# A change to a kernel

A Trainium2 kernel in raw Bass. Each change is traced through the code before it is run; then its result is given, and at the end why.

## The inputs

From the reference program:

~~~python
D_MODEL = 1024
BATCH = 1
SEQ = 1024
DEPTH = 1
N_META = 16
GRID_W = 64
BRANCH_W = D_MODEL // 2
D_MIX = 3 * BRANCH_W
NORM_EPS = 1e-6
NA_HD = 64
NA_HEADS = BRANCH_W // NA_HD
WIN_R = 8
WIN_C = 16
GLA_HEADS = 4
GLA_DV = BRANCH_W // GLA_HEADS
GLA_DK = GLA_DV // 2
GLA_KW = GLA_HEADS * GLA_DK
GLA_LR = 16
GLA_NORMALIZER = 16.0
GLA_CHUNK = 64
GLA_NORM_EPS = 1e-5
RW_N = 64
RW_HEADS = BRANCH_W // RW_N
RW_W_LORA = 64
RW_A_LORA = 64
RW_V_LORA = 32
RW_GN_EPS = 64e-5
CONV_W = 3
NA_COLS = 4 * BRANCH_W
GLA_COLS = 2 * GLA_KW + 2 * BRANCH_W + 2 * GLA_LR
RW_SHIFT_COLS = 3 * BRANCH_W + 2 * RW_W_LORA + 2 * RW_A_LORA
RW_COLS = RW_SHIFT_COLS + BRANCH_W
P_IN = NA_COLS + GLA_COLS + RW_COLS
_first_inputs = first_inputs
_narrow_inputs = first_inputs
DEPTH_2 = 2
N_MIXERS = 2
HEAD_DIM = 64
N_Q_HEADS = D_MODEL // HEAD_DIM
N_KV_HEADS = N_Q_HEADS // 4
GQA_GROUP = N_Q_HEADS // N_KV_HEADS
WINDOW = 128
BLOCK = 128
ROT_DIM = HEAD_DIM // 4
ROPE_THETA = 500000.0
def setup_inputs(seed=0):
    out = dict(first_inputs(seed))
    for name, value in second_inputs(seed + 1).items():
        if name != "x":
            out[name + "_2"] = value
    return out
def setup_inputs(seed=0):
    import zlib
    import numpy as np
    out = dict(_drawn_inputs(seed))
    spreads = {}
    factors = {'attn_sink_2': 64.0, 'lru_b_rgate_2': 55.421, 'lru_b_igate_2': 33.595}
    for name, (base, spread) in spreads.items():
        noise = np.random.default_rng([zlib.crc32(name.encode()), seed]).standard_normal(out[name].shape)
        drawn = base * np.exp(spread * noise) if base else spread * noise
        out[name] = __import__('jax').numpy.asarray(drawn.astype(out[name].dtype))
    for name, factor in factors.items():
        out[name] = (out[name] * factor).astype(out[name].dtype)
    return out
~~~

## The kernel

This version passes the check below. Parts that the changes do not touch are left out, as marked.

~~~python
from contextlib import ExitStack, contextmanager
import numpy as np
import concourse.bass as bass
from concourse import mybir
F32 = mybir.dt.float32
I32 = mybir.dt.int32
U32 = mybir.dt.uint32
ALU = mybir.AluOpType
ACT = mybir.ActivationFunctionType
AX = mybir.AxisListType
P = 128
D = 1024
KD = D // P
SEQ = 1024
META = 16
CH = 64
# ... lines 17 to 20 left out
NC = SEQ // CH
# ... lines 22 to 27 left out
HALF = (slice(0, 64), slice(64, 128))
# ... lines 29 to 36 left out
NE, FF, CAP = 16, 1024, 128
# ... lines 38 to 42 left out
        self.sem, self.n = sem, 0
    def up(self, by=1):
        self.n += by
        return self.sem, by
# ... lines 47 to 64 left out
    def sem(self, name):
        t = Tally(self.ctx.enter_context(self.nc.semaphore(f"{name}_{self.number}")))
        self.tallies.append(t)
        return t
# ... lines 69 to 82 left out
        st = Stage(k, sb, ctx)
        yield st
        st.restart()
def constants(k, sb):
# ... lines 87 to 93 left out
    def keep_where(ap, cols, base, col, part):
        gp.wait_ge(*done.now())
        gp.affine_select(out=ap, in_=ap, compare_op=ALU.is_ge, fill=0.0, base=base, pattern=[[col, cols]],
                         channel_multiplier=part).then_inc(*done.up())
# ... lines 98 to 113 left out
def block_one_norm(k, c, ps, io, hnT, sb):
    nc = k.nc
    with stage(k, sb) as st:
# ... lines 117 to 128 left out
        def sync(sp):
# ... lines 130 to 135 left out
            for i, at in enumerate((2 * BW, BW)):
                sp.dma_start(k.first[i][:, :, :], w3[:, :, at:at + P]).then_inc(*k.first_in[i].up(16))
# ... lines 138 to 157 left out
        def vector(ve):
            ve.memset(eps[:, :], 1e-6).then_inc(*eps_set.up())
            ve.wait_ge(g_in.sem, 16)
            for k in range(1, n + 2):
# ... lines 162 to 166 left out
                if k >= 2:
                    u, r = (k - 2) % 4, rows[k - 2]
                    ve.wait_ge(turned.sem, k - 1)
                    for half in range(2):
                        part = ps[2 * u + half][:, 0:512].rearrange("p (b t) -> p b t", b=4)[:, :, 0:r]
                        g = gcol[:, 4 * half:4 * half + 4].unsqueeze(2).broadcast_to([P, 4, r])
                        ve.tensor_tensor(hnT[:, 4 * half:4 * half + 4, col[k - 2]], part, g,
# ... lines 174 to 206 left out
def attention_branch(k, c, ps, io, hnT, mix, sb):
    nc = k.nc
    with stage(k, sb) as st:
# ... lines 210 to 248 left out
        V, K, Q, G = range(4)
# ... lines 250 to 255 left out
        at = {}
        for b, (kind, p) in enumerate(blocks):
            at[kind, p] = (b, sum(len(span_of[x]) for x, _ in blocks[:b]))
        turns_before = lambda s: 5 * sum(s > at[K, p][1] for p in range(NP))
# ... lines 260 to 265 left out
        def turn_bank(p, i):
            return ps[6 + (at[K, p][1] + 1 + 5 * p + i) % 2]
        def spans_done(b):
            kind, p = blocks[b]
            return at[kind, p][1] + len(span_of[kind])
# ... lines 271 to 283 left out
        def setup_gpsimd(gp):
            def select(ap, base, part, h, r, q):
                gp.wait_ge(*mask_built.now())
                gp.affine_select(out=ap, in_=ap, compare_op=ALU.is_ge, fill=NEG, base=base,
                                 pattern=[[0, h], [r, 4], [q, ap.shape[3]]], channel_multiplier=part).then_inc(*mask_built.up())
# ... lines 289 to 368 left out
        def span_free(pe, s):
            for p in range(NP):
                i = s - at[K, p][1] - 1
# ... lines 372 to 376 left out
        def project_tensor(pe, kind, p, lo, hi):
            b, s = at[kind, p]
# ... lines 379 to 391 left out
        def turn_tensor(pe, p, i):
            pe.wait_ge(*taken(at[V, p][1] + 2))
            if i < 2:
                pe.wait_ge(*taken(at[K, p][1] + i - 1))
# ... lines 396 to 401 left out
        def fill_tensor(pe, t, part):
            p = t // STEPS
            if p == NP - 1:
                lo = 2 * (t % STEPS) + part
                project_tensor(pe, G, p, lo, lo + 1)
                return
            lo = 8 * (t % STEPS) + 4 * part
            if lo < 24:
                project_tensor(pe, V, p + 1, lo, lo + 4)
            elif lo < 48:
# ... lines 412 to 417 left out
        def scores_tensor(pe, t):
            if t % STEPS == 0:
                pe.wait_ge(*taken(at[Q, t // STEPS][1] + 1))
# ... lines 421 to 475 left out
        def span_scalar(ac, kind, p, j):
            s = at[kind, p][1] + j
# ... lines 478 to 485 left out
            elif kind == K:
# ... lines 487 to 516 left out
        def gate_scalar(ac, p):
            for j in range(2):
                s = at[G, p][1] + j
# ... lines 520 to 558 left out
        def gate_vector(ve, p):
            for j in range(2):
                s = slice(512 * j, 512 * j + 512)
                ve.wait_ge(sig.sem, 2 * p + j + 1)
                ve.tensor_tensor(gate[:, p, s], bank_of(at[G, p][1] + j)[:, :], gate[:, p, s], ALU.mult).then_inc(*gated.up())
# ... lines 564 to 623 left out
def keep_masks(st, gp, done):
# ... lines 625 to 627 left out
    for d, at in ((0, 0), (1, CH - 1)):
        gp.memset(keep[:, d, :].rearrange("p (c t) -> p c t", t=CH)[:, :, at:at + 1], 0.0).then_inc(*done.up())
# ... lines 630 to 643 left out
def gla_branch(k, c, ps, io, hnT, mix, sb):
    nc = k.nc
    with stage(k, sb) as st:
# ... lines 647 to 650 left out
        gd, up = st.sb("gla_gd", [48, COLS]), st.sb("gla_up", [48, 2 * P])
# ... lines 652 to 658 left out
        S = [st.sb(f"gla_state{d}", [P, NC + 2, P]) for d in range(2)]
# ... lines 660 to 672 left out
        units = [("gd", 0, j, 0) for j in range(3)] + [("v", 0, j, 0) for j in range(2)]
        units += [("low", 0, j, d) for j in range(3) for d in range(2)]
        units += [("v", 0, j, 0) for j in range(2, 5)] + [("k", 0, j, 0) for j in range(3)] + [("q", 0, j, 0) for j in range(2)]
        units += [("low", 1, j, d) for j in range(3) for d in range(2)] + [("v", 1, j, 0) for j in range(5)]
        units += [("k", 1, j, 0) for j in range(3)] + [("q", 1, j, 0) for j in range(2)]
        units += [("sum", 0, j, h) for j in range(2) for h in range(2)]
        units += [("gate", p, j, h) for p in range(2) for h in range(2) for j in range(2)]
        units += [("sum", 1, j, h) for j in range(2) for h in range(2)]
        number = {name: u for u, name in enumerate(units)}
# ... lines 682 to 685 left out
        def claim(pe, *name):
            u = number[name]
            before = sum(reads(units[x]) for x in range(u % 3, u, 3))
# ... lines 689 to 694 left out
        def emptied_by(*name):
            u = number[name]
            return emptied[u % 3].sem, sum(reads(units[x]) for x in range(u % 3, u + 1, 3))
# ... lines 698 to 1031 left out
        def decay_vector(ve, p, j):
            n, first = len(chunks_of(j)), chunks_of(j)[0]
            for d in range(2):
                at = (1, NC)[d] if j == 0 else first + 1 - 2 * d
                ve.wait_ge(outer.sem, 2 * (5 * p + j) + d + 1)
                ve.wait_ge(ended.sem, 3 * p + 3)
                ve.tensor_tensor(S[d][:, at:at + n, :], ps[5 + d][:, 0:n * P].rearrange("p (c v) -> p c v", v=P),
# ... lines 1039 to 1129 left out
def rwkv_branch(k, c, ps, io, hnT, mix, sb):
    nc = k.nc
    with stage(k, sb) as st:
        PAIRS, GROUPS, FULL = 4, 5, 4
# ... lines 1134 to 1144 left out
        S, eps = st.sb("rw_state", [P, 2, CH]), st.sb("rw_eps", [P, 1])
        m_sc = [st.sb(f"rw_mask{d}", [P, P]) for d in range(2)]
        m_inv = [st.sb(f"rw_mask_inv{x}", [P, CH]) for x in range(2)]
        eye = st.sb("rw_eye", [P, CH])
        w3 = w_blocks(io["w_in"][0])
        s0 = slice(M0, COLS)
        g, small_in, small_done = st.sem("rw_setup"), st.sem("rw_small_in"), st.sem("rw_small_done")
        w_in = [st.sem(f"rw_w_in{i}") for i in range(3)]
        projected, copied, mixed_in, ranked, lora, tanhed = (st.sem(n) for n in (
            "projected", "raw_copied", "convolved", "low_rank", "lora", "tanhed"))
        padded, summed, excluded, grown, first_grown, ended, alpha_k, alpha_meta = (st.sem(n) for n in (
            "padded", "summed", "excluded", "grown", "first_grown", "ended", "alpha_k", "alpha_meta"))
        squared, totalled, capped, rooted, keyed, scaled_r, built = (st.sem(n) for n in (
            "squared", "totalled", "capped", "rooted", "keyed", "scaled_r", "kb_ar_built"))
        mixed_k, bonus_in, bonused, bonus_out, sig, gated = (st.sem(n) for n in (
            "mixed_k", "bonus_in", "bonus_summed", "bonus_out", "sigmoid", "gated"))
        scored, masked, p0_first, p0_made, inv_masked, eyed = (st.sem(n) for n in (
# ... lines 1162 to 1167 stand in the diff
        akv_made, akv_copied, w_made, w_copied, u_made, u0_copied, u1_copied = (st.sem(n) for n in (
            "akv_made", "akv_copied", "w_made", "w_copied", "u_made", "u0_copied", "u1_copied"))
        qp_first, q_made, p_made, ds_made, q_ready, p_ready, ds_ready = (st.sem(n) for n in (
            "qp_first", "q_made", "p_made", "ds_made", "q_ready", "p_ready", "ds_ready"))
        stepped, state, y_added = st.sem("stepped"), st.sem("state"), st.sem("y_added")
        n_sum, n_cent, n_sq, n_var, n_root, n_chain, n_done = (st.sem(n) for n in (
            "gn_sum", "gn_centred", "gn_squared", "gn_var", "gn_root", "gn_chain", "gn_done"))
        mix_out = st.sem("mix_out")
        class Lane:
            def __init__(self, G):
                t, n = work[G % 2], 1 if G % GROUPS == 0 else FULL
                self.G, self.n, self.p, self.q = G, n, G // GROUPS, G % GROUPS
                self.first = [0, 0] if self.q == 0 else [1 + FULL * (self.q - 1), 1 + NC - FULL * self.q]
                self.F = FULL * self.p + self.q - 1
                self.bank = ps[3 * (G % 2):3 * (G % 2) + 3]
                self.SC = t[:, 0:4 * n * P].rearrange("p (d h c t) -> p d h c t", d=2, h=2, t=P)
                self.KBT = t[:, 2048:2048 + 4 * n * CH].rearrange("p (h d c t) -> p h d c t", d=2, h=2, t=CH)
                self.VU = t[:, 3072:3072 + 4 * n * CH].rearrange("p (d h c t) -> p d h c t", d=2, h=2, t=CH)
                part = lambda i: t[:, 4096 + 512 * i:4096 + 512 * i + 2 * n * CH]
                tall = lambda i: part(i).rearrange("p (h c t) -> p h c t", h=2, t=CH)
                flat = lambda i: part(i).rearrange("p (d c t) -> p d c t", d=2, t=CH)
# ... lines 1189 to 1199 stand in the diff
                return slice(self.first[d], self.first[d] + self.n)
        K_ = lambda d: HALF[d]
        B_ = lambda d: HALF[1 - d]
        slot_k = lambda d: slice(CH * d, CH * d + CH)
        slot_b = lambda d: slice(CH - CH * d, 2 * CH - CH * d)
        sa, sr = slice(0, CH), slice(CH, 2 * CH)
        def temps(p):
            z, x = work[p % 2], work[1 - p % 2]
            return ([z[:, COLS * i:COLS * i + COLS] for i in range(4)], z[:, 4 * COLS:5 * COLS + 2], x[:, 0:COLS + 2],
                    [x[:, COLS + 2 + COLS * i:2 * COLS + 2 + COLS * i] for i in range(3)],
                    x[:, 4 * COLS + 2:4 * COLS + 2 + SEQ])
        def norm_tmp(p, i):
            return work[(p + 1) % 2][:, COLS + 512 * i:COLS + 512 * i + 512]
        keep = keep_masks(st, nc.gpsimd, g)
        def spans_done(p, block):
# ... lines 1215 to 1219 left out
        def setup_gpsimd(gp):
            def select(ap, n, base, col, part):
                gp.wait_ge(*g.now())
                gp.affine_select(out=ap, in_=ap, compare_op=ALU.is_ge, fill=0.0, base=base, pattern=[[col, n]],
                                 channel_multiplier=part).then_inc(*g.up())
# ... lines 1225 to 1259 left out
        def group_gpsimd(gp, G):
            L = Lane(G)
            gp.wait_ge(masked.sem, 4 * G + 4)
            for d in range(2):
                gp.tensor_tensor(L.TT[B_(d)], L.SC[B_(d), d, :, :, sa],
                                 eye[B_(d), :].unsqueeze(1).unsqueeze(1).broadcast_to([CH, 2, L.n, CH]),
# ... lines 1266 to 1341 left out
        def r_tensor(pe, p, j, lo=0, hi=KD):
            if lo == 0:
                if p == 0:
                    pe.wait_ge(copied.sem, 4 + j)
                elif j == 0:
                    pe.wait_ge(p_ready.sem, GROUPS * p)
                elif j == 1:
# ... lines 1349 to 1384 left out
        def scores_tensor(pe, G, d):
            L = Lane(G)
            if d == 0:
# ... lines 1388 to 1391 left out
                elif L.q == 1:
# ... lines 1393 to 1404 left out
        def powers_tensor(pe, G, second):
# ... lines 1406 to 1408 left out
            elif L.q >= 2:
                pe.wait_ge(q_ready.sem, 2 * (G - 1))
            for i in range(L.n):
                for h, d in (((1, 0), (0, 1)) if second else ((0, 0), (1, 1))):
                    x = pe.matmul(L.tall(2)[B_(d), h, i, :], AR[d][HALF[h], L.first[d] + i, sa],
                                  KB[d][HALF[h], L.first[d] + i, slot_b(d)])
            x.then_inc(*(p0_made if second else p0_first).up())
        def a_tensor(pe, G):
            L = Lane(G)
            pe.wait_ge(inv_masked.sem, G + 1)
            for i in range(L.n):
                for d in range(2):
                    x = pe.matmul(L.tall(2)[B_(d), :, i, :], AR[d][:, L.first[d] + i, sa], c["ident"][:, :])
# ... lines 1422 to 1430 left out
        def v_turn_tensor(pe, G):
            L = Lane(G)
            pe.wait_ge(a_copied.sem, G + 1)
            for i in range(L.n):
                for d in range(2):
                    at = CH * (L.first[d] + i)
                    x = pe.matmul(L.tall(2)[K_(d), :, i, :], v[:, at:at + CH], c["ident"][:, :])
            x.then_inc(*v_turned.up())
        def m0_t(L, d, h, i):
            return L.SC[B_(d), d, h, i, sa]
        def power(L, e, d, h, i):
            return L.M[e % 2][B_(d), h, i, :]
        def power_t(L, e, d, h, i):
            return m0_t(L, d, h, i) if e == 0 else L.MT[e][B_(d), h, i, :]
        def square_wait(pe, G, e):
            if e == 0:
                pe.wait_ge(inv_masked.sem, G + 1)
                pe.wait_ge(kb_copied.sem, 2 * G + 2)
                return
            pe.wait_ge(m_copied.sem, 5 * G + e)
            if e == 5:
                pe.wait_ge(m5_second.sem, G + 1)
            elif e == 1:
                pe.wait_ge(mt1_first.sem, G + 1)
                pe.wait_ge(mt1_copied.sem, G + 1)
            else:
                pe.wait_ge(mt_copied.sem, 3 * G + e - 1)
                if e > 2:
                    pe.wait_ge(mt_second.sem, 2 * G + e - 2)
        def square_unit(pe, L, e, h, i, side):
            for d in range(2):
                x = pe.matmul(L.tall(0)[side(d), h, i, :], power_t(L, e, d, h, i), power(L, e, d, h, i))
            return x
        def square_t_unit(pe, L, e, h, i, side):
            for d in range(2):
                x = pe.matmul(L.tall(1)[side(d), h, i, :], power(L, e, d, h, i), power_t(L, e, d, h, i))
            return x
        def inverse_wait(pe, G, e):
            if e == 1:
                pe.wait_ge(eyed.sem, 2 * G + 2)
                pe.wait_ge(akv_copied.sem, G + 1)
            else:
                pe.wait_ge(tt_added.sem, 5 * G + e - 1)
        def inverse_unit(pe, L, e, h, i):
            for d in range(2):
                x = pe.matmul(L.tall(2)[B_(d), h, i, :], power(L, e, d, h, i), L.TT[B_(d), h, i, :])
            return x
        def squares_tensor(pe, G, e):
            L = Lane(G)
            square_wait(pe, G, e)
            for h, i in L.units():
                x = square_unit(pe, L, e, h, i, B_)
# ... lines 1483 to 1488 stand in the diff
            for h, i in L.units():
                x = square_unit(pe, L, e, h, i, B_)
            x.then_inc(*m_made.up())
        def inverse_tensor(pe, G, e):
            L = Lane(G)
            inverse_wait(pe, G, e)
            for h, i in L.units():
                x = inverse_unit(pe, L, e, h, i)
            x.then_inc(*tt_made.up())
        def first_level_tensor(pe, G):
            L = Lane(G)
            square_tensor(pe, G, 1)
            for h, i in L.units():
                x = square_t_unit(pe, L, 1, h, i, B_)
            x.then_inc(*mt_made.up())
            inverse_tensor(pe, G, 1)
        def level_tensor(pe, G, e):
            squares_tensor(pe, G, e)
            if e:
                inverse_tensor(pe, G, e)
        def fourth_level_tensor(pe, G):
            L = Lane(G)
            square_wait(pe, G, 4)
            inverse_wait(pe, G, 4)
            for h, i in L.units():
                x = square_unit(pe, L, 4, h, i, K_)
                y = inverse_unit(pe, L, 4, h, i)
            x.then_inc(*m_made.up())
            y.then_inc(*tt_made.up())
        def last_level_tensor(pe, G):
            square_wait(pe, G, 5)
            inverse_tensor(pe, G, 5)
        def akv_unit(pe, L, h, i):
            for d in range(2):
                x = pe.matmul(L.tall(2)[B_(d), h, i, :], L.SC[K_(d), d, h, i, sa], L.VU[K_(d), d, h, i, :])
            return x
        def akv_tensor(pe, G):
            L = Lane(G)
            pe.wait_ge(v_copied.sem, 2 * G + 2)
            for h, i in L.units():
                x = akv_unit(pe, L, h, i)
            x.then_inc(*akv_made.up())
        def last_level_and_akv_tensor(pe, G):
            L, N = Lane(G - 1), Lane(G)
            square_wait(pe, G - 1, 5)
            inverse_wait(pe, G - 1, 5)
            pe.wait_ge(v_copied.sem, 2 * G + 2)
            old, new = L.units(), N.units()
            for u in range(len(new)):
                if u < len(old):
                    x = inverse_unit(pe, L, 5, *old[u])
                    if u == len(old) - 1:
                        x.then_inc(*tt_made.up())
                x = akv_unit(pe, N, *new[u])
            x.then_inc(*akv_made.up())
        def wu_unit(pe, L, b, h, i):
            for d in range(2):
                x = pe.matmul(L.tall(b)[K_(d), h, i, :], L.TT[B_(d), h, i, :], (L.aT, L.AKV)[b][B_(d), h, i, :])
            return x
        def wu_tensor(pe, G):
            L = Lane(G)
            pe.wait_ge(tt_added.sem, 5 * G + 5)
            for b, made in ((0, w_made), (1, u_made)):
                for h, i in L.units():
                    x = wu_unit(pe, L, b, h, i)
                x.then_inc(*made.up())
        def first_level_and_wu_tensor(pe, G):
            L, N = Lane(G - 1), Lane(G)
            old, new = L.units(), N.units()
            square_tensor(pe, G, 1)
            pe.wait_ge(tt_added.sem, 5 * (G - 1) + 5)
            for u in range(len(new)):
                x = square_t_unit(pe, N, 1, *new[u], B_)
                if u == len(new) - 1:
                    x.then_inc(*mt_made.up())
# ... lines 1564 to 1567 left out
            inverse_wait(pe, G, 1)
            for u in range(len(new)):
                x = inverse_unit(pe, N, 1, *new[u])
                if u == len(new) - 1:
                    x.then_inc(*tt_made.up())
# ... lines 1573 to 1576 left out
        def qpd_tensor(pe, G):
# ... lines 1578 to 1580 left out
            for second, (q_pairs, p_pairs) in enumerate(((across, along), (along, across))):
                if second:
                    pe.wait_ge(qp_first.sem, G + 1)
                for i in range(L.n):
                    for d, h in q_pairs:
                        q = pe.matmul(L.flat(2)[HALF[h], d, i, :], L.W[B_(d), h, i, :], L.SC[B_(d), d, h, i, sr])
                    for d, h in p_pairs:
                        x = pe.matmul(L.flat(0)[HALF[h], d, i, :], L.W[B_(d), h, i, :], L.KBT[B_(d), h, d, i, :])
# ... lines 1589 to 1613 left out
        s_bank = ps[6][:, 0:2 * CH].rearrange("p (d t) -> p d t", d=2)
        def chain_tensor(pe, G, i):
            L = Lane(G)
            if i == 0:
                pe.wait_ge(q_ready.sem, 2 * G + 2)
                pe.wait_ge(p_ready.sem, G + 1)
                pe.wait_ge(state.sem, states(G - 1, 3))
                pe.wait_ge(y_added.sem, 4 * L.F + 2)
            else:
                pe.wait_ge(state.sem, states(G, i - 1))
            at = (i, L.n - 1 - i)
            for d in range(2):
                for h in range(2):
                    pe.matmul(s_bank[HALF[h], d, :], L.P1[HALF[h], d, at[d], :], S[HALF[h], d, :])
                    x = pe.matmul(y_bank[HALF[1 - h], d, at[d], :], S[HALF[h], d, :], L.Q[HALF[h], d, at[d], :])
            x.then_inc(*stepped.up())
# ... lines 1630 to 1636 stand in the diff
                if new:
                    lora_tensor(pe, p, range(6, 12))
                chain_tensor(pe, G - 1, 1)
                fourth_level_tensor(pe, G)
                chain_tensor(pe, G - 1, 2)
            if new:
                k_tensor(pe, p, 0)
            if old:
                chain_tensor(pe, G - 1, 3)
                last_level_tensor(pe, G)
            if new:
                k_tensor(pe, p, 1)
            if old:
                wu_tensor(pe, G)
            if new:
# ... lines 1652 to 1654 left out
            elif new:
# ... lines 1656 to 1676 left out
        def tensor(pe):
            for i in range(2):
                block_tensor(pe, i, ps[3 * i:3 * i + 3], enumerate(SPANS))
            for p in range(PAIRS):
# ... lines 1681 to 1693 left out
                for q in range(GROUPS):
                    G = GROUPS * p + q
                    level_tensor(pe, G, 0)
                    if q:
                        last_level_and_akv_tensor(pe, G)
                        first_level_and_wu_tensor(pe, G)
                    else:
                        gate_tensor(pe, p, 11, 12)
                        akv_tensor(pe, G)
                        gate_tensor(pe, p, 12, 13)
                        first_level_tensor(pe, G)
                        gate_tensor(pe, p, 13, 15)
                    level_tensor(pe, G, 2)
                    if q:
                        qpd_tensor(pe, G - 1)
                    else:
# ... lines 1710 to 1718 stand in the diff
                    scores_tensor(pe, G + 1, 1)
                    powers_tensor(pe, G + 1, True)
                    if q >= 2:
                        chain_tensor(pe, G - 1, 1)
                    fourth_level_tensor(pe, G)
                    if q >= 2:
                        chain_tensor(pe, G - 1, 2)
                    a_tensor(pe, G + 1)
                    kb_tensor(pe, G + 1)
                    if q >= 2:
                        chain_tensor(pe, G - 1, 3)
                    v_turn_tensor(pe, G + 1)
            between_tensor(pe, PAIRS)
        def copy_raw(ac, raw, bank, first, counted):
            for j, (col, n) in enumerate(SPANS):
                ac.wait_ge(projected.sem, first + j + 1)
                ac.activation(raw[:, 1 + col:1 + col + n], bank[j][:, 0:n], ACT.Copy).then_inc(*counted.up())
        def lora_scalar(ac, p):
            bank, (sig0, _, sig1, _) = Lane(GROUPS * p).bank, temps(p)[0]
            for i in range(12):
# ... lines 1739 to 1744 left out
                elif j == 0:
# ... lines 1746 to 1756 left out
            ends, out = by_chunk(csum), dec[p % 2][d]
            if d == 0:
                ac.activation(out[:, :], ends[:, :, CH - 1], ACT.Exp, scale=-DECAY).then_inc(*ended.up())
            else:
                ac.activation(out[:, 0:1], ends[:, 0:1, CH - 1], ACT.Exp, scale=-DECAY).then_inc(*ended.up())
                ac.activation(out[:, 1:], ends[:, 1:, 0], ACT.Exp, scale=-DECAY).then_inc(*ended.up())
        def alpha_scalar(ac, p, d):
            excl, col = temps(p)[0][2 * d], slice(p, p + 1)
            ac.wait_ge(excluded.sem, 2 * p + d + 1)
            ac.activation(AR[d][:, :, sa], by_chunk(excl), ACT.Exp, scale=-DECAY).then_inc(*first_grown.up())
            ac.wait_ge(first_grown.sem, 2 * p + d + 1)
            ac.wait_ge(lora.sem, 12 * p + 12)
            ac.wait_ge(alpha_meta.sem, 2 * p + 2)
            ac.activation(by_chunk(excl), KB[d][:, :, slot_b(d)], ACT.Identity, bias=vec["one_k_a"][:, col],
                          scale=vec["k_a"][:, col]).then_inc(*alpha_k.up())
# ... lines 1772 to 1784 stand in the diff
                ac.activation(L.MT[e][B_(0)], L.tall(1)[K_(0)], ACT.Copy).then_inc(*(mt1_first if e == 1 else mt_copied).up())
        def front_scalar(ac, G):
            L = Lane(G)
            ac.wait_ge(a_turned.sem, G + 1)
            ac.activation(L.aT, L.tall(2), ACT.Copy).then_inc(*a_copied.up())
            ac.wait_ge(kb_turned.sem, G + 1)
            for h in range(2):
                ac.activation(L.KBT[:, h], L.flat(h), ACT.Copy).then_inc(*kb_copied.up())
            ac.wait_ge(v_turned.sem, G + 1)
            for d in range(2):
                ac.activation(L.VU[K_(d), d], L.tall(2)[K_(d)], ACT.Copy).then_inc(*v_copied.up())
        def akv_scalar(ac, G):
            L = Lane(G)
            ac.wait_ge(akv_made.sem, G + 1)
            if G >= 2:
                ac.wait_ge(state.sem, states(G - 2, 3))
            ac.activation(L.AKV, L.tall(2), ACT.Copy).then_inc(*akv_copied.up())
        def wu_scalar(ac, G):
            L = Lane(G)
            ac.wait_ge(w_made.sem, G + 1)
            for d in range(2):
                ac.activation(L.W[B_(d)], L.tall(0)[K_(d)], ACT.Copy).then_inc(*w_copied.up())
            ac.wait_ge(u_made.sem, G + 1)
            ac.activation(L.VU[B_(0), 0], L.tall(1)[K_(0)], ACT.Copy).then_inc(*u0_copied.up())
        def norm_root_scalar(ac, p):
            for i in range(2):
                t = norm_tmp(p, i)
                ac.wait_ge(n_var.sem, 2 * p + i + 1)
                ac.activation(t, ps[6 + i][:, :], ACT.Ln, bias=eps[:, 0:1], scale=1.0 / CH).then_inc(*n_root.up())
                ac.wait_ge(*n_root.now())
                ac.activation(t, t, ACT.Exp, scale=-0.5).then_inc(*n_root.up())
        def between_scalar(ac, p):
            G, old, new = GROUPS * p - 1, p > 0, p < PAIRS
            if new:
                _, raw_z, raw_x, (kx, kk, nrm), _ = temps(p)
# ... lines 1820 to 1826 stand in the diff
                lora_scalar(ac, p)
            if old:
                m_scalar(ac, G, 5)
            if old and new:
                ac.preload_act_table_set("natural_log_exp_and_others")
                grow_scalar(ac, p, 0)
            if old:
                wu_scalar(ac, G)
            if new:
                copy_raw(ac, raw_z, zb, spans_done(p, 0) - 3, copied)
            if new and not old:
                lora_scalar(ac, p)
                ac.preload_act_table_set("natural_log_exp_and_others")
                grow_scalar(ac, p, 0)
            if new:
                grow_scalar(ac, p, 1)
# ... lines 1843 to 1870 left out
        def scalar(ac):
# ... lines 1872 to 1878 left out
            for p in range(PAIRS):
                between_scalar(ac, p)
                front_scalar(ac, GROUPS * p)
                gate_scalar(ac, p, 0)
                for q in range(GROUPS):
                    G = GROUPS * p + q
                    m_scalar(ac, G, 1)
                    mt_scalar(ac, G, 1)
                    akv_scalar(ac, G)
                    m_scalar(ac, G, 2)
                    mt_scalar(ac, G, 2)
                    if q:
                        wu_scalar(ac, G - 1)
                    m_scalar(ac, G, 3)
                    mt_scalar(ac, G, 3)
                    if q == 0:
                        gate_scalar(ac, p, 1)
# ... lines 1896 to 1902 stand in the diff
        def convolve(ve, out, blk, raw, copies):
            tap = lambda i: conv[:, i, blk:blk + 1]
            ve.wait_ge(copied.sem, copies)
            ve.tensor_scalar(out[:, s0], raw[:, 1 + M0:1 + COLS], tap(1), None, ALU.mult).then_inc(*mixed_in.up())
            ve.wait_ge(*mixed_in.now())
            ve.scalar_tensor_tensor(out[:, s0], raw[:, M0:COLS], tap(0), out[:, s0], ALU.mult, ALU.add).then_inc(*mixed_in.up())
            ve.wait_ge(*mixed_in.now())
            ve.scalar_tensor_tensor(out[:, s0], raw[:, 2 + M0:2 + COLS], tap(2), out[:, s0], ALU.mult,
                                    ALU.add).then_inc(*mixed_in.up())
        def sums_vector(ve, p, d):
            sig_, csum = temps(p)[0][2 * d:2 * d + 2]
            ve.wait_ge(lora.sem, 12 * p + 5 + d)
            ve.wait_ge(padded.sem, 8 * p + 4)
            for ins in chunk_sums(ve, csum, sig_, keep, d):
                ins.then_inc(*summed.up())
        def masks_vector(ve, G, d):
            L = Lane(G)
            mask = m_sc[1 if d and L.q else 0]
            ve.wait_ge(scored.sem, 2 * G + d + 1)
            for h in range(2):
                ve.tensor_tensor(L.SC[:, d, h], L.bank[h][:, 0:L.n * P].rearrange("p (c t) -> p c t", t=P),
                                 mask[:, :].unsqueeze(1).broadcast_to([P, L.n, P]), ALU.mult).then_inc(*masked.up())
        def powers_vector(ve, G):
            L = Lane(G)
            ve.wait_ge(p0_made.sem, G + 1)
            ve.tensor_tensor(L.part(0).rearrange("p (u t) -> p u t", t=CH),
# ... lines 1929 to 1937 stand in the diff
            ve.wait_ge(m_made.sem, 5 * G + 5)
# ... lines 1939 to 1945 stand in the diff
            ve.wait_ge(u_made.sem, G + 1)
            ve.tensor_copy(L.VU[B_(1), 1], L.tall(1)[K_(1)]).then_inc(*u1_copied.up())
        def qpd_vector(ve, G):
            L = Lane(G)
            ve.wait_ge(q_made.sem, G + 1)
            for d in range(2):
                ve.tensor_tensor(L.Q[:, d], L.flat(2)[:, d], AR[d][:, L.cols(d), sr], ALU.add).then_inc(*q_ready.up())
            ve.wait_ge(p_made.sem, G + 1)
            ve.tensor_tensor(L.part(5).rearrange("p (u t) -> p u t", t=CH),
                             L.bank[0][:, 0:2 * L.n * CH].rearrange("p (u t) -> p u t", t=CH),
                             eye[:, :].unsqueeze(1).broadcast_to([P, 2 * L.n, CH]), ALU.add).then_inc(*p_ready.up())
            ve.wait_ge(ds_made.sem, G + 1)
            ve.wait_ge(ended.sem, 3 * (L.p + 1))
            for d in range(2):
                ve.tensor_tensor(L.ds[:, d], L.flat(1)[:, d],
# ... lines 1961 to 1964 left out
        def chain_vector(ve, G, i):
# ... lines 1966 to 1970 left out
            at = (i, L.n - 1 - i)
            ve.wait_ge(stepped.sem, FULL * L.F + i + 1)
            ve.wait_ge(ds_ready.sem, 2 * G + 2)
            for d in range(2):
                ve.scalar_tensor_tensor(S[:, d, :], s_bank[:, d, :],
                                        dec[L.p % 2][d][:, L.first[d] + at[d]:L.first[d] + at[d] + 1], L.ds[:, d, at[d], :],
                                        ALU.mult, ALU.add).then_inc(*state.up())
        def y_vector(ve, G, chained):
# ... lines 1979 to 1985 left out
            for d in range(2):
                part = y[:, (L.first[d] - 1) * CH:(L.first[d] - 1 + FULL) * CH]
                bank = ps[7][:, 256 * d:256 * d + 256]
                if L.q <= 2 and not chained:
                    ve.tensor_copy(part, bank).then_inc(*y_added.up())
                    continue
                ve.wait_ge(y_added.sem, y_added.n - d)
                if chained:
                    ve.tensor_tensor(part[HALF[0]], bank[HALF[1]], part[HALF[0]], ALU.add)
                    ve.tensor_tensor(part[HALF[1]], bank[HALF[0]], part[HALF[1]], ALU.add).then_inc(*y_added.up())
                else:
                    ve.tensor_tensor(part, bank, part, ALU.add).then_inc(*y_added.up())
# ... lines 1998 to 2004 left out
            ve.wait_ge(alpha_k.sem, 2 * p + d + 1)
            ve.wait_ge(mixed_in.sem, 6 + 9 * p + 3)
            ve.wait_ge(padded.sem, 8 * p + 8)
            ve.tensor_tensor(excl, kx, excl, ALU.mult).then_inc(*mixed_k.up())
        def norm_vector(ve, p, i):
            col = lambda n: vec[n][:, p:p + 1]
            s, tmp = slice(512 * i, 512 * i + 512), norm_tmp(p, i)
            ve.wait_ge(n_root.sem, 4 * p + 2 * i + 2)
            ve.scalar_tensor_tensor(y[:, s], y[:, s], col("ln_g"), tmp, ALU.mult, ALU.mult).then_inc(*n_chain.up())
            ve.wait_ge(*n_chain.now())
            ve.scalar_tensor_tensor(y[:, s], y[:, s], col("ln_b"), bonus[:, s], ALU.add, ALU.add).then_inc(*n_chain.up())
            ve.wait_ge(*n_chain.now())
            ve.tensor_tensor(y[:, s], y[:, s], gate[:, s], ALU.mult).then_inc(*n_done.up())
        def between_vector(ve, p):
            G, old, new = GROUPS * p - 1, p > 0, p < PAIRS
# ... lines 2020 to 2027 stand in the diff
                tt_vector(ve, G, 4)
                chain_vector(ve, G - 1, 2)
                if new:
                    sums_vector(ve, p, 0)
                chain_vector(ve, G - 1, 3)
                y_vector(ve, G - 1, True)
                tt_vector(ve, G, 5)
                if new:
                    sums_vector(ve, p, 1)
                u_vector(ve, G)
            elif new:
                ve.wait_ge(padded.sem, 8)
            if old:
                qpd_vector(ve, G)
            if new:
# ... lines 2043 to 2088 left out
            elif old:
# ... lines 2090 to 2103 left out
        def vector(ve):
# ... lines 2105 to 2111 left out
            for p in range(PAIRS):
# ... lines 2113 to 2122 left out
                for q in range(GROUPS):
                    G = GROUPS * p + q
                    mt_vector(ve, G, 1)
                    if q:
                        tt_vector(ve, G - 1, 5)
                    tt_vector(ve, G, 1)
                    if q:
                        u_vector(ve, G - 1)
                    else:
                        gate_vector(ve, p, 0)
                    mt_vector(ve, G, 3)
                    tt_vector(ve, G, 2)
                    if q:
                        qpd_vector(ve, G - 1)
                    if q == 0:
                        gate_vector(ve, p, 1)
                    if q == 1:
# ... lines 2140 to 2148 stand in the diff
                    powers_vector(ve, G + 1)
                    if q >= 2:
                        chain_vector(ve, G - 1, 1)
                    m5_vector(ve, G)
                    tt_vector(ve, G, 4)
                    if q >= 2:
                        chain_vector(ve, G - 1, 2)
                        chain_vector(ve, G - 1, 3)
                        y_vector(ve, G - 1, True)
            between_vector(ve, PAIRS)
        setup_gpsimd(nc.gpsimd)
        gpsimd(nc.gpsimd)
        sync(nc.sync)
        tensor(nc.tensor)
        scalar(nc.scalar)
        vector(nc.vector)
# ... lines 2165 to 2191 left out
def block_one_out(k, ps, io, mix, X, sb):
    nc = k.nc
    with stage(k, sb) as st:
# ... lines 2195 to 2227 left out
        def tensor(pe):
            def product(t, h, b):
                at, cols = slice(t * P, (t + 1) * P), slice(512 * h, 512 * h + 512)
                src = mix_first[:, at] if b == 0 else first[:, b, at] if t < TOGETHER else xt[t % 2][:, b, :]
# ... lines 2232 to 2293 left out
def transpose_x(nc, c, ps, X, xT, st, x_in=None):
    turned, even, odd = st.sem("x_turned"), st.sem("x_even_copied"), st.sem("x_odd_copied")
    def part(i):
# ... lines 2297 to 2311 left out
    def scalar(ac):
        for i in range(0, 2 * NT, 2):
            ac.wait_ge(turned.sem, i + 1)
            ac.activation(*part(i), ACT.Copy).then_inc(*even.up())
    def vector(ve):
        for i in range(1, 2 * NT, 2):
            ve.wait_ge(turned.sem, i + 1)
            ve.tensor_copy(*part(i)).then_inc(*odd.up())
# ... lines 2320 to 2322 left out
def windowed_attention(k, c, ps, io, X, mix, sb):
    nc = k.nc
    with stage(k, sb) as st:
# ... lines 2326 to 2368 left out
        def setup_gpsimd(gp):
# ... lines 2370 to 2372 left out
            for base, col, part in ((0, 1, -1), (2 * P, -1, 1)):
                gp.wait_ge(*g.now())
                gp.affine_select(out=mask[:, :], in_=mask[:, :], compare_op=ALU.is_ge, fill=NEG, base=base,
                                 pattern=[[col, 3 * P]], channel_multiplier=part).then_inc(*g.up())
# ... lines 2377 to 2402 left out
        def part(m):
# ... lines 2404 to 2413 left out
        def product_tensor(pe, s, lo, hi):
            m = ORDER[s]
            t = m // 2
            if lo == 0:
# ... lines 2418 to 2423 left out
                elif s >= 4:
# ... lines 2425 to 2430 left out
        def turn_tensor(pe, s):
# ... lines 2432 to 2436 left out
            elif s >= 2:
# ... lines 2438 to 2467 left out
        def cos_vector(ve, s):
            ve.wait_ge(raw_copied.sem, s + 1)
            ve.tensor_tensor(part(ORDER[s]), raw[:, side(s)], cos[:, tokens_of(s)], ALU.mult).then_inc(*cosined.up())
        def sin_vector(ve, s):
# ... lines 2472 to 2475 left out
            ve.tensor_tensor(part(ORDER[s]), part(ORDER[s]), tmp[:, side(s)], ALU.add).then_inc(*rotated.up())
# ... lines 2477 to 2661 left out
def lru(k, c, ps, io, X, mix, sb):
    nc = k.nc
    with stage(k, sb) as st:
# ... lines 2665 to 2863 left out
        def vector(ve):
# ... lines 2865 to 2890 left out
            for n in range(N):
# ... lines 2892 to 2904 left out
                for u, (x, z) in enumerate(lanes):
                    at = 0 if z == 0 else SEQ - 1
                    back = slice(0, SEQ) if z == 0 else slice(SEQ - 1, None, -1)
                    ve.wait_ge(rooted.sem, 4 * n + u + 1)
                    ve.memset(rr[u][:, at:at + 1], 1.0).then_inc(*first.up())
# ... lines 2910 to 2954 left out
def moe(k, c, ps, io, layer, X, rows, out, sb):
    nc = k.nc
    with stage(k, sb) as st:
# ... lines 2958 to 2964 left out
        at, atf = st.sb("m_top_at", [NE, CAP], U32), st.sb("m_top_at_float", [NE, CAP])
# ... lines 2966 to 3018 left out
        def tensor(pe):
            pe.matmul(ps[7][:, 0:P], c["ones"][:, :], c["before"][:, :]).then_inc(*placed.up())
            for k in range(NT + 2):
# ... lines 3022 to 3044 left out
                if k >= 2:
# ... lines 3046 to 3049 left out
                    elif k >= 4:
# ... lines 3051 to 3246 left out
        def vector(ve):
            ve.tensor_reduce(aff[:, 0, NE:], c["after"][:, :], AX.X, ALU.add).then_inc(*numbered.up())
# ... lines 3249 to 3280 left out
            def round_of_eight(i):
# ... lines 3282 to 3285 left out
                ve.max_index(at[:, s], top[:, s], affT[:, :]).then_inc(*topped.up())
# ... lines 3287 to 3333 left out
            ve.tensor_copy(atf[:, :], at[:, :]).then_inc(*topped.up())
# ... lines 3335 to 3498 left out
def rope_tables():
# ... lines 3500 to 3503 left out
    for h in (0, 64):
        for i in range(rot // 2):
            for at in (h + i, h + i + rot // 2):
                cos[at], sin[at] = np.cos(angle[i]), np.sin(angle[i])
# ... lines 3508 to 3531 left out
~~~

## The check

Each version is built for the chip and then run in the instruction-level simulator with its race detector on. The run must end, and the outputs must be finite and agree with the reference within bounds. A version can fail by a data race, a semaphore race, a deadlock, NaN or inf, wrong values, a read of memory that it has not written, or a refusal by the build. The simulator fills memory that was never written with NaN and refuses most reads of bytes that still belong to an earlier tile.

## Change 1, to the kernel above

~~~diff
--- before.py
+++ after.py
@@ -1162,6 +1162,7 @@
             "scored", "masked", "inv_first", "inv_made", "inv_masked", "eyed"))
         a_turned, a_copied, kb_turned, kb_copied, v_turned, v_copied = (st.sem(n) for n in (
             "a_turned", "a_copied", "kb_turned", "kb_copied", "v_turned", "v_copied"))
+        third_made = st.sem("third_made")
         m_made, m_copied, mt_made, mt1_copied, mt_copied, tt_made, tt_added = (st.sem(n) for n in (
             "m_made", "m_copied", "mt_made", "mt1_copied", "mt_copied", "tt_made", "tt_added"))
         mt1_first, mt_second, m5_second = (st.sem(n) for n in ("mt1_first_half", "mt_second_half", "m5_second_half"))
@@ -1189,11 +1190,16 @@
                 self.M, self.MT = (tall(0), tall(1)), (None, tall(4), tall(5), tall(4), tall(5))
                 self.TT, self.aT, self.AKV, self.W = tall(2), tall(3), tall(6), tall(0)
                 self.Q, self.P1, self.ds = flat(4), flat(5), flat(6)
-                self.part = part
+                self.part, self.t = part, t
             def tall(self, i):
                 return self.bank[i][:, 0:2 * self.n * CH].rearrange("p (h c t) -> p h c t", h=2, t=CH)
             def flat(self, i):
                 return self.bank[i][:, 0:2 * self.n * CH].rearrange("p (d c t) -> p d c t", d=2, t=CH)
+            def side_by_side(self, h, i):
+                at = CH * (h * self.n + i)
+                return self.t[:, 5120:7168].rearrange("p (x m) -> p x m", x=2)[:, :, at:at + CH]
+            def pairs(self, h):
+                return self.bank[1 + h][:, 0:self.n * P].rearrange("p (c x t) -> p c x t", x=2, t=CH)
             def units(self):
                 return [(h, i) for i in range(self.n) for h in range(2)]
             def cols(self, d):
@@ -1483,6 +1489,16 @@
                 y = square_t_unit(pe, L, e, h, i, K_)
             x.then_inc(*m_made.up())
             y.then_inc(*mt_made.up())
+        def third_level_tensor(pe, G):
+            L = Lane(G)
+            square_wait(pe, G, 3)
+            inverse_wait(pe, G, 3)
+            for h, i in L.units():
+                x = square_unit(pe, L, 3, h, i, K_)
+                for d in range(2):
+                    y = pe.matmul(L.pairs(h)[B_(d), i], power(L, 3, d, h, i), L.side_by_side(h, i)[B_(d)])
+            x.then_inc(*m_made.up())
+            y.then_inc(*third_made.up())
         def square_tensor(pe, G, e):
             L = Lane(G)
             square_wait(pe, G, e)
@@ -1630,7 +1646,7 @@
         def between_tensor(pe, p):
             G, old, new = GROUPS * p - 1, p > 0, p < PAIRS
             if old:
-                level_tensor(pe, G, 3)
+                third_level_tensor(pe, G)
                 if new:
                     lora_tensor(pe, p, range(0, 6))
                 chain_tensor(pe, G - 1, 0)
@@ -1710,9 +1726,8 @@
                         gate_tensor(pe, p, 15, 16)
                     if q == GROUPS - 1:
                         break
-                    squares_tensor(pe, G, 3)
+                    third_level_tensor(pe, G)
                     scores_tensor(pe, G + 1, 0)
-                    inverse_tensor(pe, G, 3)
                     powers_tensor(pe, G + 1, False)
                     if q >= 2:
                         chain_tensor(pe, G - 1, 0)
@@ -1772,13 +1787,21 @@
         def m_scalar(ac, G, e):
             L = Lane(G)
             ac.wait_ge(m_made.sem, 5 * G + e)
-            if e == 5:
+            if e == 4:
+                for d in range(2):
+                    x = ac.activation(L.M[0][B_(d)], L.tall(0)[K_(d)], ACT.Copy)
+                x.then_inc(*m_copied.up())
+            elif e == 5:
                 ac.activation(L.M[1][B_(0)], L.tall(0)[K_(0)], ACT.Copy).then_inc(*m_copied.up())
             else:
                 ac.activation(L.M[e % 2], L.tall(0), ACT.Copy).then_inc(*m_copied.up())
+        def mt4_scalar(ac, G):
+            L = Lane(G)
+            ac.wait_ge(third_made.sem, G + 1)
+            ac.activation(L.MT[4][:, 0], L.pairs(0)[:, :, 1], ACT.Copy).then_inc(*mt_copied.up())
         def mt_scalar(ac, G, e):
             L = Lane(G)
-            ac.wait_ge(mt_made.sem, 4 * G + e)
+            ac.wait_ge(mt_made.sem, 3 * G + e)
             if e == 2:
                 ac.activation(L.MT[e], L.tall(1), ACT.Copy).then_inc(*mt_copied.up())
             else:
@@ -1820,7 +1843,7 @@
                 zb, xb = Lane(GROUPS * p).bank, Lane(GROUPS * p + 1).bank
             if old:
                 m_scalar(ac, G, 4)
-                mt_scalar(ac, G, 4)
+                mt4_scalar(ac, G)
             if new:
                 ac.wait_ge(padded.sem, 8 * p + 4)
             if old and new:
@@ -1896,7 +1919,7 @@
                     if q == GROUPS - 1:
                         break
                     m_scalar(ac, G, 4)
-                    mt_scalar(ac, G, 4)
+                    mt4_scalar(ac, G)
                     m_scalar(ac, G, 5)
                     front_scalar(ac, G + 1)
             between_scalar(ac, PAIRS)
@@ -1929,9 +1952,19 @@
                              L.bank[2][:, 0:2 * L.n * CH].rearrange("p (u t) -> p u t", t=CH),
                              m_inv[1 if L.q else 0][:, :].unsqueeze(1).broadcast_to([P, 2 * L.n, CH]),
                              ALU.mult).then_inc(*inv_masked.up())
+        def mt4_vector(ve, G):
+            L = Lane(G)
+            ve.wait_ge(third_made.sem, G + 1)
+            ve.tensor_copy(L.MT[4][:, 1], L.pairs(1)[:, :, 1]).then_inc(*mt_second.up())
+        def tt3_vector(ve, G):
+            L = Lane(G)
+            ve.wait_ge(third_made.sem, G + 1)
+            for h in range(2):
+                x = ve.tensor_tensor(L.TT[:, h], L.pairs(h)[:, :, 0], L.TT[:, h], ALU.add)
+            x.then_inc(*tt_added.up())
         def mt_vector(ve, G, e):
             L = Lane(G)
-            ve.wait_ge(mt_made.sem, 4 * G + e)
+            ve.wait_ge(mt_made.sem, 3 * G + e)
             ve.tensor_copy(L.MT[e][B_(1)], L.tall(1)[K_(1)]).then_inc(*(mt1_copied if e == 1 else mt_second).up())
         def m5_vector(ve, G):
             L = Lane(G)
@@ -1939,7 +1972,7 @@
             ve.tensor_copy(L.M[1][B_(1)], L.tall(0)[K_(1)]).then_inc(*m5_second.up())
         def tt_vector(ve, G, e):
             L = Lane(G)
-            ve.wait_ge(tt_made.sem, 5 * G + e)
+            ve.wait_ge(tt_made.sem, 4 * G + (e if e < 3 else e - 1))
             ve.tensor_tensor(L.part(2), L.bank[2][:, 0:2 * L.n * CH], L.part(2), ALU.add).then_inc(*tt_added.up())
         def u_vector(ve, G):
             L = Lane(G)
@@ -2020,8 +2053,8 @@
             if new:
                 (excl0, _, excl1, _), raw_z, raw_x, (kx, kk, nrm), tmp = temps(p)
             if old:
-                mt_vector(ve, G, 4)
-                tt_vector(ve, G, 3)
+                mt4_vector(ve, G)
+                tt3_vector(ve, G)
                 chain_vector(ve, G - 1, 0)
                 chain_vector(ve, G - 1, 1)
                 m5_vector(ve, G)
@@ -2140,9 +2173,9 @@
                         chain_vector(ve, G - 1, 0)
                     if q == GROUPS - 1:
                         break
-                    mt_vector(ve, G, 4)
+                    mt4_vector(ve, G)
                     masks_vector(ve, G + 1, 0)
-                    tt_vector(ve, G, 3)
+                    tt3_vector(ve, G)
                     if q >= 2:
                         chain_vector(ve, G - 1, 0)
                     masks_vector(ve, G + 1, 1)
~~~

### Trace

1. Hunks in order.
- New semaphore `third_made`.
- `Lane`: `self.t`; `side_by_side` (SBUF columns 5120:7168 of `work`); `pairs(h)` (PSUM `bank[1 + h]`, shape c, x, t).
- `third_level_tensor`: waits of level 3, squares into `bank[0]`, a merged matmul into banks 1 and 2; increments `m_made`, `third_made`.
- `between_tensor`: `level_tensor(G, 3)` replaced.
- `tensor`: `squares_tensor(G, 3)` replaced, `inverse_tensor(G, 3)` removed from after `scores_tensor(G + 1, 0)`.
- `m_scalar`: new branch e == 4; new `mt4_scalar` (bank 1 to `MT[4][:, 0]`); `mt_made` stride 4 to 3.
- `between_scalar`, `scalar`: call `mt4_scalar`.
- New `mt4_vector` (bank 2 to `MT[4][:, 1]`), `tt3_vector` (banks 1, 2 added to `TT`); `mt_vector` stride 3; `tt_vector` stride 4.
- `between_vector`, `vector`: call the new functions.

2. Layout of `side_by_side`. `part(i)` starts at 4096 + 512i: part 2 (`TT`) at 5120, part 4 at 6144. The range 5120:7168 split by x=2 gives m = 1024, so x=0 starts at `TT`, x=1 at part 4, which is `MT[3]` by `(None, tall(4), tall(5), tall(4), tall(5))`. The offset `CH * (h * n + i)` matches `tall`'s (h, c, t): n=4, h=1, i=3 gives 448:512; n=1, h=1 gives 64:128. In bounds. The moving operand is [64, 2, 64], 128 columns.

3. Values. The old inverse product is `power(3).T @ TT`, the old transposed square `power(3).T @ power_t(3)` with `power_t(3) = MT[3]`. The merged matmul yields both: x=0 the inverse term, x=1 `MT[4]`. Output `pairs(h)[B_(d), i]` spans n·128 ≤ 512 columns, one bank. Results sit on `B_(d)`, and `MT[4]` is read at `B_(d)`, so the unswapped full-partition copies are right. Both d halves are written, so all 128 partitions read later are written. `tt3_vector` adds x=0 into `TT[:, h]` with one PSUM input: legal.

4. `m_scalar` e == 4. `square_unit(..., K_)` writes `tall(0)[K_(d)]`; the new copy moves it to `M[0][B_(d)]`, which is where `power(4)` reads. One increment on the second copy keeps `m_copied` at five per G. The body of `squares_tensor` is partly left out; nothing here rests on it.

5. Counts.
- `mt_made` per G: level 0, first level, level 2: three. Waits 3G + e for e = 1..3 give 1, 2, 3 for G=0, 31..33 for G=10, 58..60 for G=19.
- `tt_made` per G: e = 1, 2, 4, 5: four. Waits 4G+1, 4G+2, 4G+3, 4G+4. For G=0 the fourth comes in `last_level_and_akv_tensor(1)`, before G=1's first; value 4 is unambiguous.
- `third_made`: one per G; G=0..3 in the loop, G=4 in `between_tensor(1)`, G=19 in `between_tensor(4)`. Waits G+1 agree.
- `mt_copied`: e = 2, 3 and `mt4_scalar`, three; `mt_second`: e = 3 and `mt4_vector`, two; `tt_added`: five. `square_wait(4)` asks 3G+3 and 2G+2, both reachable.

6. May PE overwrite banks 1 and 2 at level 3? Bank 1 was last read by `mt_scalar(G, 3)` and `mt_vector(G, 3)`; `square_wait(3)` waits `mt_copied` 3G+2 and `mt_second` 2G+1. Bank 2 was last read by `tt_vector(G, 2)`; `inverse_wait(3)` waits `tt_added` 5G+2. These same waits order the writes of `MT[3]` and `TT` before the merged read. Closed by those lines.

7. Is the target `MT[4]` (part 5) free? It held `MT[2]`, read by PE at level 2; the copies wait `third_made`, raised by a later matmul, and the Trainium skill, "TensorE: Matmul & The Clock Gate", states that matmuls finish in program order. `P1 = flat(5)` of G-2 was read by `chain_tensor(G - 2, ·)`, earlier on PE still. No conflict here.

8. Next PE writes to these banks. `fourth_level_tensor` writes banks 0 and 2 after `mt_second` 2G+2 and `tt_added` 5G+3, covering both vector reads of bank 2. Bank 1 is next written by `wu_unit` b=1 after `tt_added` 5G+5, and `mt_copied` 3G+3 was awaited earlier. Closed.

9. Deadlock? The inverse wait `tt_added` 5G+2 now precedes `scores_tensor(G + 1, 0)`. `tt_vector(G, 2)` stands before `masks_vector(G + 1, 0)` on VectorE and needs `tt_made` 4G+2 from level 2, already issued; `u_vector(G - 1)` before it needs the first level. No cycle through these waits.

10. Who reads bank 1 after `third_made`? `mt4_scalar` reads `L.pairs(0)[:, :, 1]`: bank 1, all 128 partitions. `tt3_vector` with h=0 reads `L.pairs(0)[:, :, 0]`: bank 1, all 128 partitions, other columns. Before the change ScalarE read bank 1 on `K_(0)`, VectorE on `K_(1)`, different quadrants, and `tt_vector` read only bank 2. Now two engines share bank and quadrant.

11. Are they ordered? `mt4_scalar` waits only `third_made`; `tt3_vector` waits only `third_made`.
- Loop, G=0: VectorE runs `mt4_vector(0)`, `masks_vector(1, 0)`, `tt3_vector(0)`. The masks wait `scored` ≥ 3, raised by `scores_tensor(1, 0)`. Its d == 0 waits are left out. For G=0, `mt_copied` ≥ 3 is `mt4_scalar(0)`'s own signal, and the printed PE wait for it is in `fourth_level_tensor`, which also waits on `tt3_vector` itself. In time the masks delay the vector read, but no printed line orders it.
- Between, G=4: `between_vector(1)` runs `mt4_vector(4)` then `tt3_vector(4)` directly; these lines are printed whole. `between_scalar(1)` runs `m_scalar(4, 4)` then `mt4_scalar(4)`, also printed whole. Both engines are released by the end of the same PE level (`m_made` 24, `third_made` 5). ScalarE does two half copies of bank 0, then reads bank 1; VectorE copies bank 2, then reads bank 1. No semaphore joins them, and they fall close in time. The same holds at G=9, 14, 19.

12. Is read against read a fault? The Trainium skill, "PSUM — Partial Sum Buffer", states that a ScalarE read and a VectorE read of one bank and quadrant collide, even on disjoint columns, and that guarding goes by bank and quadrant, not by address. The reads of step 10 are exactly that pair. Bank 2 is read by VectorE alone, and bank 0 at e == 4 by ScalarE alone, so those are clear.

13. Weighing. Layout, values, counts and write-after-read waits close. The one fault is the unordered ScalarE and VectorE reads of `bank[1]` in `mt4_scalar` and `tt3_vector`: unordered on every schedule in the between stage from G=4, and by the printed lines already at G=0. The remaining doubt is whether the detector counts two reads of disjoint columns; the check lists a PSUM bank conflict among its races. The forecast is a data race by PSUM bank conflict.

Verdict before the run: it fails with a data race (chance of passing: 17 in 100).

### Result

The version failed with a data race.

~~~text
PsumBankConflict: PSUM bank conflict (core 0): DVE READ(bank1) and the earlier Activation READ(bank1) both use PSUM bank 1, partitions 0-31, and nothing orders them: the earlier instruction is Activation instruction #545 and engine DVE is only synchronized with Activation instructions through #542.
Prior Instruction I-14474 : ACT Activation wait:S[third_made_5]>=1 out=[dt.float32@rw_lane0_5_set+6656:[[7680, 128], [1, 64]]] in=[dt.float32@bank1_set+64:[[512, 128], [1, 64]], 0, 1, 0] func=ActivationFunctionType.Copy  update:S[mt_copied_5]++1
Current Instruction I-15554 : DVE TensorTensor wait:S[third_made_5]>=1 out=[dt.float32@rw_lane0_5_set+5120:[[7680, 128], [1, 64]]] in=[dt.float32@bank1_set:[[512, 128], [1, 64]], dt.float32@rw_lane0_5_set+5120:[[7680, 128], [1, 64]]] op=AluOpType.add 
~~~

## Trying a fix

Step 11 found this. Both messages wait `third_made` at 1, so G=0: Activation #545 is `mt4_scalar` (`bank1_set+64`, `mt_copied`), the DVE TensorTensor is `tt3_vector` with h=0 (`bank1_set`). `tt3_vector` must wait for that Activation's `mt_copied` count, 3G + 3.

~~~diff
--- before.py
+++ after.py
@@ -1959,4 +1959,5 @@
         def tt3_vector(ve, G):
             L = Lane(G)
+            ve.wait_ge(mt_copied.sem, 3 * G + 3)
             ve.wait_ge(third_made.sem, G + 1)
             for h in range(2):
~~~

`mt_copied` rises three times per G, the third in `mt4_scalar`, so the wait orders the bank 1 reads at every G, in loop and between stage. ScalarE reaches `mt4_scalar` after level 3, and no printed wait there needs `tt3_vector`, so no cycle shows. Later increments come from ScalarE too, after the counted ones. Bank 2 stays with VectorE, and PE's `tt_added` wait covers both reads. Left-out waits and a hidden second fault remain the risk. Chance of passing: 88 in 100.

The patched version passed the check.

The run confirms that ordering the bank 1 reads clears the fault, with no deadlock and no second fault shown; the patched version was not run on a chip. The patch is a cure and keeps the whole merged level. It gives up one overlap: the wait stands before both adds, although the head 1 add reads bank 2 and has no ScalarE read to wait for.

## Why change 1 failed

The deciding rule comes from the Trainium skill, "PSUM — Partial Sum Buffer": two engines on one bank and quadrant at the same time collide, read against read included, even on disjoint columns. In the passing kernel `tt_vector` read only bank 2, and the level-4 copies out of bank 1 used `K_(0)` and `K_(1)`, different quadrants.

On a chip, overlapping reads would raise `PSUM_COLLISION` and return wrong data by that page; whether they overlap there is not run.

The trace in hindsight. Steps 10 and 12 decided it: the two readers of `bank[1]` and the read-against-read rule. Three side remarks are false, and the forecast does not rest on the first two. Step 3 says that the output `pairs(h)[B_(d), i]` spans n·128 columns; that is the span of `pairs(h)`, and the output of one matmul, indexed by `i`, is 128 columns. Step 4 calls the body of `squares_tensor` partly left out, but the kernel prints it whole. Step 13 says that the check lists a PSUM bank conflict among its races, but the printed check names only a data race and a semaphore race.

Step 11 left G=0 partly open because the `d == 0` waits of `scores_tensor` are left out; the message shows G=0 unordered, VectorE being synchronized only through #542 while the read is #545. It leaned more on G=4, 9, 14, 19, which the message does not show. The patched version passed with the wait at every G, which does not show by itself that those four raced before.

Step 13's doubt about two reads of disjoint columns is settled: the detector counts them.

To carry over. When a change packs two matmul results into one PSUM bank, list the engines that read or write each bank and quadrant afterwards, and look for semaphore waits, direct or through other engines, that order each pair. A shared wait on the producer does not order two readers, and disjoint columns do not make the order unnecessary.
